# A change to a kernel

A Trainium2 kernel in raw Bass. Each change is traced through the code before it is run; then its result is given, and at the end why.

## The inputs

From the reference program:

~~~python
D_MODEL = 1024
BATCH = 1
SEQ = 512
DEPTH = 1
NSA_HEADS = 8
NSA_KV_GROUPS = 2
NSA_GROUP = NSA_HEADS // NSA_KV_GROUPS
NSA_HEAD_DIM = 64
ROPE_DIM = NSA_HEAD_DIM // 4
ROPE_THETA = 500000.0
CMP_BLOCK = 32
CMP_STRIDE = 16
CMP_HIDDEN = 256
SLC_BLOCK = 64
SLC_TOPK = 16
WINDOW = 512
Q_BLOCK = 128
RET_HEADS = 4
RET_QK_DIM = 128
RET_V_DIM = 256
RET_CHUNK = 128
RET_ROPE_THETA = 10000.0
D_FF = 2816
CONV_WIDTH = 3
EPS = 1e-6
NEG = -1e30
NSA_Q_W = NSA_HEADS * NSA_HEAD_DIM
NSA_KV_W = NSA_KV_GROUPS * NSA_HEAD_DIM
RET_QK_W = RET_HEADS * RET_QK_DIM
RET_V_W = RET_HEADS * RET_V_DIM
IN_SPLITS = (NSA_Q_W, 6 * NSA_KV_W, 3 * NSA_HEADS, RET_QK_W, RET_QK_W, RET_V_W, RET_V_W, 2 * D_MODEL)
IN_PROJ_W = sum(IN_SPLITS)
DEPTH_2 = 2
CHUNK = 64
PLE_DIM = 256
MIX_WIDTH = D_MODEL // 2
POOL_WINDOWS = (2, 4, 8, 16)
POOL_GROUPS = len(POOL_WINDOWS)
POOL_GROUP_DIM = MIX_WIDTH // POOL_GROUPS
ATTN_HEADS = 4
ATTN_HEAD_DIM = MIX_WIDTH // (2 * ATTN_HEADS)
N_BRANCHES = 3
def setup_inputs(seed=0):
    out = dict(first_inputs(seed))
    for name, value in second_inputs(seed + 1).items():
        if name != "x":
            out[name + "_2"] = value
    return out
def setup_inputs(seed=0):
    import zlib
    import numpy as np
    out = dict(_drawn_inputs(seed))
    spreads = {}
    factors = {'cmp_pe_k': 200.0,
     'cmp_pe_v': 8.0,
     'ret_gn_w': 6.121,
     'norm_ffn_w': 2.694,
     'ffn_conv_b': 4.808,
     'lam_k1_2': 5.075,
     'norm_ple_g_2': 3.775}
    for name, (base, spread) in spreads.items():
        noise = np.random.default_rng([zlib.crc32(name.encode()), seed]).standard_normal(out[name].shape)
        drawn = base * np.exp(spread * noise) if base else spread * noise
        out[name] = jnp.asarray(drawn.astype(out[name].dtype))
    for name, factor in factors.items():
        out[name] = (out[name] * factor).astype(out[name].dtype)
    return out
~~~

## The kernel

This version passes the check below. Parts that the changes do not touch are left out, as marked.

~~~python
from contextlib import ExitStack, contextmanager
import numpy as np
import concourse.bass as bass
from concourse import mybir
F32 = mybir.dt.float32
F32R = mybir.dt.float32r
ALU = mybir.AluOpType
ACT = mybir.ActivationFunctionType
AX = mybir.AxisListType
P = 128
S = 512
QT = S // P
D = 1024
# ... lines 14 to 16 left out
UNIT = 8 * P
BLOCK = 2 * UNIT
LO_PARTS = 4
HEADS, KVG, DH = 8, 2, 64
CMP_BLOCK, CMP_STRIDE, CMP_HIDDEN = 32, 16, 256
NCMP = (S - CMP_BLOCK) // CMP_STRIDE + 1
ROPE_DIM, ROPE_THETA = DH // 4, 500000.0
# ... lines 24 to 28 left out
LAYER_HEADS = 4
# ... lines 30 to 32 left out
NSA_UNITS = 20
# ... lines 34 to 65 left out
K_ID, K_ONE, K_BD, K_CAUSAL, K_CHUNK = 0, 128, 256, 384, 512
K_CMPA = 640
K_CMPM = K_CMPA + QT * NCMP
K_CNT = K_CMPM + QT * NCMP
K_N = K_CNT + PH * 16
# ... lines 71 to 76 left out
    def now(self):
        return self.base + self.k
# ... lines 79 to 81 left out
    def up(self, n=1):
        self.k += n
        return n
# ... lines 85 to 95 left out
def build(nc, stream, xT, tab, decay, rope, par1, par2, pT, out):
    ctx = ExitStack()
    with ctx:
        def sb(name, shape, dt=F32):
            return ctx.enter_context(nc.sbuf_tensor(name, shape, dt))
        def sem(name):
            return ctx.enter_context(nc.semaphore(name))
        bank = [ctx.enter_context(nc.psum_tensor(f"bank{i}", [P, S], F32)) for i in range(2)]
        both = ctx.enter_context(nc.psum_tensor("both", [P, 2 * S], F32))
        bank += [both[:, 0:S], both[:, S:2 * S]]
        bank += [ctx.enter_context(nc.psum_tensor(f"bank{i}", [P, S], F32)) for i in range(4, 8)]
        scores = both[:, :].rearrange("p (e s) -> p e s", e=2)
        b_s0, b_s1, b_cmp, b_o, b_r0, b_r1 = bank[2:8]
# ... lines 109 to 114 left out
        y_lo = sb("y_lo", [P, 12, S], F32R)
        h = sb("h", [P, KD, S])
        m = sb("m", [P, KD, S])
        par = sb("par", [P, PAR_N])
        cst = sb("cst", [P, K_N])
        rstd = sb("rstd", [P, S])
        ssum = sb("ssum", [P, S])
        ta = sb("ta", [P, 16 + S])
        tb = sb("tb", [P, 16 + S])
        td = sb("td", [P, 16 + S])
        tile_c = sb("tile_c", [P, S])[:, :]
        prob = sb("prob", [P, 2, S])
        pt = sb("pt", [P, 2, S])
        small = sb("small", [P, 64])
        mix_gain = sb("mix_gain", [P, LAYERS * KD])
        work = sb("work", [P, 9 * S + 288])
        ident = cst[:, K_ID:K_ID + P]
        ones = cst[:, K_ONE:K_ONE + P]
        ones2 = cst[:, K_BD:K_BD + P]
        tile_a, tile_b, tile_d = ta[:, 16:], tb[:, 16:], td[:, 16:]
        eps = small[:, 60:61]
        decay_t = h[:, 0:4, :]
        rope_cn, rope_sn, rope_cr, rope_sr = (h[:, 4 + i, :] for i in range(4))
        def w1(at, n):
            return work[:, at:at + n]
        k_sw = [w1(g * S, S) for g in range(KVG)]
        v_sw = [w1((2 + g) * S, S).rearrange("p (a f) -> p a f", f=P) for g in range(KVG)]
        rv = w1(4 * S, 2 * S).rearrange("p (a f) -> p a f", f=RDV)
        rp = w1(6 * S, 1280)
# ... lines 144 to 159 stand in the diff
                 .rearrange("p (m g c) -> p m g c", g=2, c=NCMP) for i in range(2)]
        xc_lo = [y_lo[:, 2 * i:2 * i + 2, :].rearrange("p a s -> p (a s)")[:, 0:992]
                 .rearrange("p (m g c) -> p m g c", g=2, c=NCMP) for i in range(2)]
# ... lines 163 to 169 stand in the diff
        first_unit_landed = sem("first_unit_landed")
        landed = [sem("block_landed_0"), sem("block_landed_1")]
        hi_done = sem("unit_hi_done")
        lo_done = sem("unit_lo_done")
        unit_done = sem("unit_done")
# ... lines 175 to 181 left out
        hidden_copied = sem("hidden_copied")
# ... lines 183 to 212 left out
        value_rows_copied = sem("value_rows_copied")
        outputs_copied = sem("outputs_copied")
        query_turned = sem("query_turned")
        hidden_ready = sem("hidden_ready")
# ... lines 217 to 222 stand in the diff
        probs_ready = sem("probs_ready")
        probs_transposed = sem("probs_transposed")
        probs_copied = sem("probs_copied")
        values_added = sem("values_added")
# ... lines 227 to 231 left out
        vector_step = sem("vector_step")
# ... lines 233 to 236 left out
        def conv_unit_slot(j):
            return (j // 2) % 2, slice((j % 2) * UNIT, (j % 2 + 1) * UNIT)
# ... lines 239 to 260 left out
        def _(pool):
            def lo_part(u, j, width=UNIT // LO_PARTS):
                s, cols = conv_unit_slot(j)
                pool.wait_ge(hi_done, u + 1)
                for q in range(LO_PARTS):
                    part = slice(cols.start + q * UNIT // LO_PARTS, cols.start + q * UNIT // LO_PARTS + width)
                    pool.tensor_tensor(w_lo[:, s, part], raw[:, s, part], w_hi[:, s, part],
                                       ALU.subtract).then_inc(lo_done, 1)
# ... lines 269 to 303 left out
        def _(act):
            def hi_part(u0, j):
                g4 = u0 + (j // 4) * 4
                j %= 4
                s, cols = conv_unit_slot(j)
# ... lines 309 to 311 left out
                act.activation(w_hi[:, s, cols], raw[:, s, cols], ACT.Copy).then_inc(hi_done, 1)
# ... lines 313 to 319 left out
            ptp, ptr, pv = Count(), Count(), Count()
# ... lines 321 to 330 left out
            def square(k, scale=1.0):
                act.activation(m[:, k, :], h[:, k, :], ACT.Square, scale=scale).then_inc(x_square_ready, 1)
            def operand_hi(k, gain):
                act.activation(a_hi[:, k, :], h[:, k, :], ACT.Copy, scale=gain).then_inc(hi_tile_ready, 1)
            act.dma_start(raw[:, 0, 0:UNIT], stream[0, :, 0:UNIT]).then_inc(first_unit_landed, 16)
            act.dma_start(cst[:, K_ONE:K_BD], tab[:, K_ONE:K_BD]).then_inc(ones_landed, 16)
            act.wait_ge(first_unit_landed, 16)
            act.activation(w_hi[:, 0, 0:UNIT], raw[:, 0, 0:UNIT], ACT.Copy).then_inc(hi_done, 1)
# ... lines 339 to 350 left out
            act.dma_start(cst[:, 0:K_ONE], tab[:, 0:K_ONE]).then_inc(constants_landed, 16)
            act.dma_start(cst[:, K_BD:], tab[:, K_BD:]).then_inc(constants_landed, 16)
# ... lines 353 to 366 left out
            def compress_input(kv, g):
# ... lines 368 to 371 left out
                for par_ in range(2):
                    for half in range(2):
                        src = t16[g * DH:(g + 1) * DH, half:half + NCMP, par_::2]
# ... lines 375 to 377 left out
            def hidden_gelu(kv):
                load_table(ACT.Gelu_apprx_tanh)
                act.wait_ge(hidden_copied, kv + 1)
                rows = hidden_rows[kv][0:KVG * NCMP, 0:CMP_HIDDEN]
                act.activation(rows, rows, ACT.Gelu_apprx_tanh).then_inc(gelu_ready, gelu.up())
            def turn_query(t):
                for g in range(KVG):
                    act.activation(q_turned[g * DH:(g + 1) * DH, :], m[(1 - g) * DH:(2 - g) * DH, t + 3, :],
                                   ACT.Copy).then_inc(query_turned, 1)
            for j in range(1, NSA_UNITS):
# ... lines 388 to 392 left out
                if j == 14:
                    act.wait_ge(to_activate, pre.due())
                    act.activation(gn, gn, ACT.Sigmoid).then_inc(activated, res.up())
                    turn_query(0)
            hidden_gelu(1)
            load_table(ACT.Exp)
            def softmax_step(parts, last_scale):
                act.wait_ge(max_ready, mx.due())
                for n, (dst, src, b) in enumerate(parts):
                    ins = act.activation(dst, src, ACT.Exp, bias=small[:, b:b + 1], scale=last_scale,
                                         accum_out=small[:, b + 4:b + 5])
                ins.then_inc(exp_ready, ex.up())
            def copy_transposed(parts):
                act.wait_ge(values_added, pv.due())
                act.wait_ge(probs_transposed, ptp.due())
                for dst, src in parts:
                    ins = act.activation(dst, src, ACT.Copy)
                ins.then_inc(probs_copied, ptr.up())
            def lower_half():
                act.wait_ge(values_added, pv.now() + 1)
                act.activation(tile_a[0:DH, :], b_o[DH:P, :], ACT.Copy).then_inc(lower_half_copied, 1)
            def output_hi(t):
                act.wait_ge(output_scaled, 4 * t + 4)
                for e in range(2):
                    act.activation(y_hi[:, 2 * t + e, :], rg[:, e, :], ACT.Copy, scale=small[:, 24 + e:25 + e])\
                        .then_inc(output_rounded, 1)
            def value_rows(e, src):
# ... lines 420 to 437 stand in the diff
                    if j == 5:
                        rps.up(3)
                        value_rows(1, b_r1)
                        if t > 0:
                            output_hi(t - 1)
                    if j == 6:
                        rps.up(2)
                        act.wait_ge(product_ready, rps.now())
                        act.activation(rq, b_r0[:, :], ACT.Copy).then_inc(outputs_copied, 1)
                        act.activation(rk, b_r1[:, :], ACT.Copy).then_inc(outputs_copied, 1)
                        rps.up(1)
                    if j == 7 and t < RH - 1:
                        turn_query(t + 1)
# ... lines 451 to 458 stand in the diff
            lower_half()
            act.wait_ge(tables_used, 1)
            act.dma_start(h[:, :, :], xT).then_inc(x_landed, 16)
            act.wait_ge(to_activate, pre.due())
            for half in range(2):
                act.activation(m[:, 4 * half:4 * half + 4, :], m[:, 4 * half:4 * half + 4, :],
# ... lines 465 to 473 left out
            tile_root(rstd[:, :], b_r1[:, :], 1.0 / D)
# ... lines 475 to 482 left out
            for c in FFN_CHUNKS:
                with repeat(act, c // 2, [(pre, 2), (res, 2)]) as b:
                    for j in range(4):
                        ahead(b * 4 + u, j)
                        if j % 2 == 1:
                            act.wait_ge(to_activate, pre.due())
                            act.activation(tile_c, tile_c, ACT.Silu).then_inc(activated, res.up())
# ... lines 490 to 503 left out
            for layer in range(LAYERS):
# ... lines 505 to 512 left out
                act.activation(lam, lam, ACT.Exp).then_inc(activated, res.up())
# ... lines 514 to 544 left out
                for n in range(36):
# ... lines 546 to 562 left out
                    if n == 24:
                        act.dma_start(prob[:, :, :], pT[layer]).then_inc(p_landed, 16)
# ... lines 565 to 585 left out
        def _(pe):
# ... lines 587 to 592 left out
            score, prb, ptp, ptr, pv = (Count() for _ in range(5))
            ofree = Count()
            rin, rps, rfree = Count(), Count(), Count()
            def product(dst, w, rhs_hi, rhs_lo, nk, first=None, start=True, stop=True, ks=None, read=None):
                s, c0 = w
                for k in (range(nk) if ks is None else ks):
                    if first is not None:
                        first(k)
                    cols = slice(c0 + k * P, c0 + (k + 1) * P)
# ... lines 602 to 608 left out
            def unit(u0, j, lag, dsts, rhs, nk, first=None, start=True, stop=True, read=None):
                s, cols = conv_unit_slot(j)
# ... lines 611 to 645 left out
            def first_unit(j, first=None, between=None):
                s, cols = conv_unit_slot(j)
# ... lines 648 to 667 left out
            def hidden_unit(kv, q):
                u = U_HIDDEN[kv][q]
                s, cols = conv_unit_slot(u % 4)
# ... lines 671 to 681 left out
            def hidden_transposes(kv):
                pe.wait_ge(gelu_ready, cx.due())
                for k in range(2):
                    ins = pe.transpose((b_cmp, b_r0)[kv][:, k * 64:k * 64 + KVG * NCMP],
                                       hidden_rows[kv][0:KVG * NCMP, k * P:(k + 1) * P],
                                       ident[0:KVG * NCMP, 0:KVG * NCMP])
                ins.then_inc(transposed, tout.up())
            def compress(kv):
                pe.wait_ge(hidden_ready, kv + 1)
                w2 = par[:, C1_W2 + kv * 128:C1_W2 + (kv + 1) * 128].rearrange("p (k d) -> p k d", d=DH)
                for g in range(KVG):
                    for k in range(2):
                        hc = hid[:, k, g * NCMP:(g + 1) * NCMP]
                        if kv == 0:
                            ins = pe.matmul(b_r0[g * DH:(g + 1) * DH, 0:NCMP], w2[:, k, :], hc,
                                            start=k == 0, stop=k == 1)
                        else:
                            ins = pe.matmul(b_r1[0:NCMP, g * DH:(g + 1) * DH], hc, w2[:, k, :],
                                            start=k == 0, stop=k == 1)
                ins.then_inc(compressed, cp.up())
            for u in range(4, NSA_UNITS - 1):
# ... lines 703 to 708 left out
                if u == 4:
                    pe.wait_ge(constants_landed, 32)
                    result_transposes(0, 2, b_r0, prob[:, 0, :])
                    result_transposes(0, 3, b_cmp, prob[:, 1, :])
                if u == 12:
                    result_transposes(0, U_GATES, b_r0, prob[:, 0, :])
                if u == 14:
                    hidden_transposes(0)
                if u == 16:
                    compress(0)
            pe.wait_ge(hi_done, NSA_UNITS)
            pe.wait_ge(lo_done, NSA_UNITS * LO_PARTS)
            s, cols = conv_unit_slot(NSA_UNITS - 1)
            pe.matmul(b_cmp[:, 64:128], w_hi[:, s, cols.start:cols.start + P], a_hi[:, 0, 0:64],
                      start=True, stop=True).then_inc(unit_done, 1)
            for t in range(RH):
# ... lines 725 to 732 stand in the diff
                def ret_transposes(dst, src):
                    pe.wait_ge(retention_input_ready, rin.due())
                    for a in range(QT):
                        ins = pe.transpose(dst[:, a * P:(a + 1) * P], src[:, a * P:(a + 1) * P], ident)
                    ins.then_inc(product_ready, rps.up())
                def ret_values(e, dst):
                    at = 0
                    for a in range(QT):
                        n = S - a * P
                        ins = pe.matmul(dst[:, a * P:S], rv[:, a, e * P:(e + 1) * P], rp[:, at:at + n],
                                        start=a == 0, stop=a == QT - 1, skip_group_check=True)
                        at += n
                    ins.then_inc(product_ready, rps.up())
                def attention_scores(j):
                    g, i = j // QT, j % QT
# ... lines 748 to 754 stand in the diff
                                        k_sw[g][at, 0:n], start=True, stop=True)
                    ins.then_inc(scores_ready, score.up())
                def attention_transposes(j):
# ... lines 758 to 780 stand in the diff
                        pe.wait_ge(retention_input_ready, rin.due())
                        ret_scores(0, b_r0)
                        ret_scores(1, b_r1)
                    if j == 3:
                        pe.wait_ge(product_read, rfree.due())
                        ret_transposes(b_r0, tile_c)
                        pe.wait_ge(product_read, rfree.due())
                        ret_scores(2, b_r1)
                    if j == 4:
                        pe.wait_ge(value_rows_copied, 2 * t + 1)
                        ret_scores(3, b_r0)
                        pe.wait_ge(product_read, rfree.due())
                        ret_transposes(b_r1, tile_b)
                    if j == 5:
                        pe.wait_ge(product_read, rfree.due())
                        pe.wait_ge(value_rows_copied, 2 * t + 2)
                        ret_values(0, b_r0)
                        ret_values(1, b_r1)
                    if j == 6:
                        pe.wait_ge(outputs_copied, 2 * t + 2)
# ... lines 801 to 809 stand in the diff
                        attention_transposes(j)
                attention_scores(0)
                for j in range(RET_UNITS):
                    unit(u0, j, 2, [bank[j % 2][:, :]], a_op(), 8, lambda k, j=j: beside(j, k))
# ... lines 814 to 823 left out
            def together(u0, ways, late, rhs, nk, first, lags=()):
                hi, lo = rhs
                for part in (range(nk - late), range(nk - late, nk)):
                    for j in range(ways):
                        s, cols = conv_unit_slot(j)
                        if part[0] == 0:
                            pe.wait_ge(lo_done, u0 * LO_PARTS + (j + 1) * LO_PARTS)
                            pe.wait_ge(evac, u0 + (j + 5 - (lags[j] if j < len(lags) else 4)))
                        ins = product(bank4(j), (s, cols.start), hi, lo, nk, first if j == 0 else None,
                                      ks=part)
                        if part[0] > 0:
# ... lines 835 to 843 left out
            pairs(U_YA, YA_UNITS, y_op(8), 4, lambda k: pe.wait_ge(attention_out_rounded, KVG * (k + 1)))
# ... lines 845 to 860 left out
            for layer in range(LAYERS):
# ... lines 862 to 868 left out
                def attention_scores(s):
# ... lines 870 to 873 left out
                    for e, dst in enumerate((b_s0, b_s1)):
                        rows = slice(64 * e, 64 * (e + 1))
# ... lines 876 to 878 left out
                def attention_transposes(s):
                    if s > 0 and s % QT == 0:
                        pe.wait_ge(head_root_ready, layer * LAYER_HEADS + s // QT)
# ... lines 882 to 886 left out
                    ins.then_inc(probs_transposed, ptp.up())
                def attention_values(s):
# ... lines 889 to 894 left out
                    for a in range(i + 1):
                        ins = pe.matmul(b_o[:, i * P:(i + 1) * P], vn[:, hd, a, :],
                                        pt[:, 0, a * P:(a + 1) * P], start=a == 0, stop=a == i,
                                        skip_group_check=True)
# ... lines 899 to 968 left out
        def _(dve):
# ... lines 970 to 993 left out
            def split(at, src):
                V.tensor_copy(y_hi[:, at, :], src).then_inc(vector_step, steps.up())
# ... lines 996 to 1011 left out
            def square_tile(k, last, tmp=tile_a):
# ... lines 1013 to 1015 left out
                if k:
                    ins = V.tensor_tensor(ssum[:, :], ssum[:, :], tmp, ALU.add)
# ... lines 1018 to 1023 left out
            def rms():
                V.wait_ge(root_ready, root.due())
                V.reciprocal(rstd[:, :], rstd[:, :]).then_inc(vector_step, steps.up())
                V.wait_ge(vector_step, steps.now())
            def rope_in(src, u0, j, swap):
                scaled(tile_a, src, u0, j)
                V.sem_inc(wait_placed, 1)
                V.stream_shuffle(tile_b, tile_a, swap).then_inc(vector_step, steps.up())
            def rope_out(dst, cos, sin):
                V.wait_ge(vector_step, steps.now())
                V.tensor_tensor(tile_b, tile_b, sin, ALU.mult).then_inc(vector_step, steps.up())
                V.tensor_tensor(tile_a, tile_a, cos, ALU.mult).then_inc(vector_step, steps.up())
                V.wait_ge(vector_step, steps.now())
                return V.tensor_tensor(dst, tile_a, tile_b, ALU.add)
            V.memset(small[:, :], 0.0).then_inc(vector_step, steps.up())
            V.memset(ta[:, 0:16], 0.0).then_inc(vector_step, steps.up())
# ... lines 1040 to 1046 stand in the diff
            V.wait_ge(to_activate, pre.now())
            V.wait_ge(hi_done, 1)
            V.tensor_tensor(w_lo[:, 0, 0:UNIT], raw[:, 0, 0:UNIT], w_hi[:, 0, 0:UNIT], ALU.subtract)\
                .then_inc(first_lo_done, 1)
            V.wait_ge(first_gain_landed, 16)
            for k in range(KD):
                V.wait_ge(first_hi_ready, k + 1)
                V.scalar_tensor_tensor(out=a_lo[:, k, :], in0=h[:, k, :], scalar=par[:, C1_MIX + k:C1_MIX + k + 1],
                                       in1=a_hi[:, k, :], op0=ALU.mult, op1=ALU.subtract)\
                    .then_inc(a_tile_ready, a_rdy.up())
            for k in range(1, KD):
# ... lines 1058 to 1060 left out
                ins = V.tensor_tensor(ssum[:, :], m[:, 0, :] if k == 1 else ssum[:, :], m[:, k, :], ALU.add)
# ... lines 1062 to 1066 left out
            V.tensor_copy(small[:, 20:21], h[:, 0, 0:1]).then_inc(x_used, 1)
# ... lines 1068 to 1070 left out
            def compress_operand(kv):
# ... lines 1072 to 1074 left out
                V.tensor_tensor(xf, xf, pe_.unsqueeze(2).to_broadcast([P, 16, 2 * NCMP]), ALU.add)\
# ... lines 1076 to 1089 left out
            def hidden_in(kv):
                arrive(0, U_HIDDEN[kv][3])
                V.tensor_copy(hidden_rows[kv][0:KVG * NCMP, 0:CMP_HIDDEN],
                              (b_o, b_r1)[kv][0:KVG * NCMP, 0:CMP_HIDDEN]).then_inc(hidden_copied, 1)
                V.wait_ge(hidden_copied, kv + 1)
# ... lines 1095 to 1104 left out
            def next_query(t):
                V.tensor_copy(qt, m[:, t + 3, :]).then_inc(to_transpose, tin.up())
                V.wait_ge(to_transpose, tin.now())
            def rope_unit(u, dst):
                rope_in(bank4(NSA_BANK[u]), 0, u, SWAP_NSA)
                rope_out(dst, rope_cn, rope_sn).then_inc(vector_step, steps.up())
# ... lines 1111 to 1121 left out
            scaled(prob[:, 0, :], bank4(NSA_BANK[U_GATES]), 0, U_GATES)
# ... lines 1123 to 1127 left out
            V.tensor_copy(gn, b_r0[:, :].rearrange("p (i c) -> p i c", c=P)[:, :, 0:24])\
                .then_inc(to_activate, pre.up())
            V.wait_ge(to_activate, pre.now())
            rope_unit(U_QUERY[2], m[:, 5, :])
            passed(15)
# ... lines 1133 to 1163 stand in the diff
            def row_tile(x, n):
                return x[:, n, :]
            def next_gates(t):
                for g in range(KVG):
                    at = 3 * t + 12 * g
                    V.tensor_copy(gates[:, :, 3 * g:3 * g + 3], gn[:, :, at:at + 3])\
# ... lines 1170 to 1194 stand in the diff
                if j < 2:
                    rope_in(src, u0, j, SWAP_RET)
                elif j in (2, 3):
                    dst = tile_c if j == 2 else tile_b
                    scaled(dst, src, u0, j)
                    V.tensor_copy(small[:, 20:21], dst[:, 0:1])\
                        .then_inc(retention_input_ready, rin.up())
                    V.wait_ge(retention_input_ready, rin.now())
                elif j in (4, 7):
                    scaled(row_tile(m, t * 2 + (j - 4) // 3), src, u0, j)
                else:
                    scaled(rg[:, j - 5, :], src, u0, j)
            p_at = [0, 512, 896, 1152, 1280]
            def decayed(t, a, src):
                n = S - a * P
                V.wait_ge(product_ready, rps.due())
                V.tensor_tensor(rp[:, p_at[a]:p_at[a + 1]], src[:, 0:n], row_tile(decay_t, t)[:, 0:n],
                                ALU.mult).then_inc(product_read, rfree.up())
                V.wait_ge(product_read, rfree.now())
            def attention_out(t, g):
                rows = slice(g * DH, (g + 1) * DH)
                low, out_rows = tile_a[0:DH, :], tile_a[rows, :]
                V.wait_ge(lower_half_copied, 2 * t + g + 1)
                pv.due(4)
# ... lines 1219 to 1224 stand in the diff
                V.tensor_tensor(row_tile(y_lo, t + 8)[rows, :], out_rows, hi, ALU.subtract)\
                    .then_inc(attention_out_rounded, rounded.up())
                V.wait_ge(attention_out_rounded, rounded.now())
            def inverse_root(t, quarter):
                if quarter == 0:
                    V.wait_ge(root_ready, root.due())
                cols = slice(quarter * P, (quarter + 1) * P)
                ins = V.reciprocal(ssum[:, cols], ssum[:, cols])
# ... lines 1233 to 1239 left out
            def output_lo(t):
                V.wait_ge(output_rounded, 2 * t + 2)
                for e in range(2):
                    V.scalar_tensor_tensor(out=y_lo[:, 2 * t + e, :], in0=rg[:, e, :],
                                           scalar=small[:, 24 + e:25 + e], in1=y_hi[:, 2 * t + e, :],
                                           op0=ALU.mult, op1=ALU.subtract).then_inc(y_tile_ready, y_rdy.up())
                V.wait_ge(y_tile_ready, y_rdy.now())
            def outputs_in(t):
                V.wait_ge(outputs_copied, 2 * t + 2)
                rps.due(2)
                V.tensor_tensor(tile_c, rq, rk, ALU.add).then_inc(retention_input_ready, rin.up())
                V.wait_ge(retention_input_ready, rin.now())
            def slot(t, j):
                last = t - 1 if t > 0 else None
                step_maxima(j)
                if j == 7 and t < RH - 1:
                    next_query(t + 1)
                if j > 0 and j != 6:
# ... lines 1258 to 1269 stand in the diff
                    attention_out(t, 0)
                if last is not None and j == 1:
                    V.wait_ge(output_gated, 4 * last + 4)
                if j == 1:
                    rope_out(rq, rope_cr, rope_sr).then_inc(vector_step, steps.up())
                if j == 2:
                    rope_out(rk, rope_cr, rope_sr).then_inc(retention_input_ready, rin.up())
                    V.wait_ge(retention_input_ready, rin.now())
                if j == 3:
                    decayed(t, 0, b_r0)
                    decayed(t, 1, b_r1)
                if last is not None and j < 4:
                    inverse_root(last, j)
                if j == 4:
                    rps.due()
                    decayed(t, 2, b_r1)
                if j == 5:
                    decayed(t, 3, b_r0)
# ... lines 1288 to 1293 left out
                if j == 7:
                    V.wait_ge(product_ready, rps.due())
                    V.tensor_copy(small[:, 24:26], par[:, C1_GN + 2 * t:C1_GN + 2 * t + 2])\
# ... lines 1297 to 1316 left out
            V.tensor_copy(small[:, 21:22], m[:, 7, 0:1]).then_inc(to_activate, pre.up())
# ... lines 1318 to 1320 left out
            V.tensor_copy(small[:, 20:21], rq[:, 0:1]).then_inc(tables_used, 1)
# ... lines 1322 to 1364 left out
            def operand_lo(layer, k, gain):
                V.wait_ge(hi_tile_ready, layer * KD + k + 1)
                V.scalar_tensor_tensor(out=a_lo[:, k, :], in0=h[:, k, :], scalar=gain, in1=a_hi[:, k, :],
                                       op0=ALU.mult, op1=ALU.subtract).then_inc(a_tile_ready, a_rdy.up())
# ... lines 1369 to 1429 left out
            V.tensor_copy(small[:, 20:21], par[:, 0:1]).then_inc(parameters_used, 1)
# ... lines 1431 to 1433 left out
            for layer in range(LAYERS):
# ... lines 1435 to 1451 left out
                V.tensor_scalar(small[:, 18:19], small[:, 17:18], small[:, 16:17], linit,
                                     ALU.subtract, ALU.subtract).then_inc(vector_step, steps.up())
# ... lines 1454 to 1471 left out
                def qk_out(j):
                    x, root_tile = value[j % 2], square[j % 2]
                    V.wait_ge(root_ready, root.due())
                    V.reciprocal(root_tile, root_tile).then_inc(vector_step, steps.up())
# ... lines 1476 to 1485 left out
                def head_inverse(hd, c, parts=2):
                    if c == 0:
                        V.wait_ge(head_root_ready, layer * LAYER_HEADS + hd + 1)
                    cols = slice(c * S // parts, (c + 1) * S // parts)
                    V.reciprocal(ssum[:, cols], ssum[:, cols]).then_inc(vector_step, steps.up())
# ... lines 1491 to 1499 left out
                def step_probs(s):
                    n = (s % QT + 1) * P
                    V.wait_ge(exp_ready, ex.due())
                    V.reciprocal(small[:, 12:14], small[:, 4:6]).then_inc(vector_step, steps.up())
# ... lines 1504 to 1512 left out
                def pooled_out(g):
                    V.wait_ge(product_ready, rps.due())
                    scale = par[:, C2_PSCALE + g:C2_PSCALE + g + 1]
# ... lines 1516 to 1572 left out
                def attention_out():
                    V.wait_ge(values_added, pv.due(4))
                    V.tensor_copy(tile_c, b_o[:, :]).then_inc(attention_out_read, ofree.up())
# ... lines 1576 to 1623 left out
                def late_norm(n):
# ... lines 1625 to 1628 left out
                    if n in (13, 19):
                        cols = slice(n // 19 * (S // 2), (n // 19 + 1) * (S // 2))
                        V.reciprocal(late_tile[:, cols], late_tile[:, cols]).then_inc(vector_step, steps.up())
# ... lines 1632 to 1636 left out
                for n in range(36):
                    br, half, j = n // 12, n // 6 % 2, n % 6
# ... lines 1639 to 1736 left out
                V.tensor_copy(small[:, 20:21], par[:, 0:1]).then_inc(parameters_used, 1)
                V.wait_ge(parameters_used, layer + 2)
def _tables():
# ... lines 1740 to 1745 left out
    half = ROPE_DIM // 2
# ... lines 1747 to 1763 left out
    cst = np.zeros((P, K_N), f)
# ... lines 1765 to 1771 left out
    for i in range(QT):
        seen = CMP_STRIDE * np.arange(NCMP)[None, :] + CMP_BLOCK - 1 <= i * P + q
# ... lines 1774 to 1778 left out
def _unit(w, tiles):
    out = np.zeros((P, 8, P), np.float32)
    for at, (k, n) in enumerate(tiles):
        part = w[k * P:(k + 1) * P, n * P:(n + 1) * P]
# ... lines 1783 to 1788 left out
def _stream(x):
    units = []
    w = x["w_in"][0]
    at = np.cumsum([0, 512, 768, 24, 512, 512, 1024, 1024, 2048])
# ... lines 1793 to 1812 left out
    rows = x["w_nsa_branch"][0].reshape(HEADS, DH, D)
# ... lines 1814 to 1818 left out
    up, down, t0 = x["w_ffn_up"][0], x["w_ffn_down"][0], 0
# ... lines 1820 to 1824 left out
    for i in range(LAYERS):
        w = x["w_in_2"][i]
        a, cx, cb, cc, q, k, v = (w[:, 512 * j:512 * (j + 1)] for j in range(7))
        gates = w[:, 3584:]
# ... lines 1829 to 1881 left out
def kernel(**inputs):
# ... lines 1883 to 1885 left out
    cst, decay, rope = _tables()
# ... lines 1887 to 1898 left out
~~~

## The check

Each version is built for the chip and then run in the instruction-level simulator with its race detector on. The run must end, and the outputs must be finite and agree with the reference within bounds. A version can fail by a data race, a semaphore race, a deadlock, NaN or inf, wrong values, a read of memory that it has not written, or a refusal by the build. The simulator fills memory that was never written with NaN and refuses most reads of bytes that still belong to an earlier tile.

## Change 1, to the kernel above

~~~diff
--- before.py
+++ after.py
@@ -144,16 +144,16 @@
         rg = sb("rg", [P, 2, S])[:, :, :]
         pooled = [rg[:, i, :] for i in range(2)]
         at = 6 * S + 1280
-        kc = w1(at, 32)
         vc = w1(at + 32, P)
         gn = w1(at + 160, QT * 24).rearrange("p (i c) -> p i c", c=24)
         gates = small[:, 28:52].rearrange("p (i c) -> p i c", c=6)
         final_gain, start_gain, start_root = (small[:, 28 + 8 * i:36 + 8 * i] for i in range(3))
         eps_squared = small[:, 61:62]
         hid = w1(at + 256, 128).rearrange("p (k c) -> p k c", c=64)
-        hidden_rows = (tile_c, tile_b)
-        pc = w1(at + 384, 32)
-        ptc = w1(at + 416, P)
+        kc = w1(at + 416, 64)
+        cmp_max, cmp_scale = w1(at + 384, 32), w1(at + 480, 32)
+        cmp_rows = sb("cmp_prob", [P, 2 * S])[:, :]
+        cmp_seen = cmp_rows.rearrange("p (r c) -> p r c", c=32)[:, :, 0:NCMP]
         rq, rk = h[:, 4, :], h[:, 5, :]
         qt, q_turned = tile_d, m[:, 7, :]
         xc_hi = [y_hi[:, 2 * i:2 * i + 2, :].rearrange("p a s -> p (a s)")[:, 0:992]
@@ -163,7 +163,10 @@
         xc = rp[:, 0:992].rearrange("p (m g c) -> p m g c", g=2, c=NCMP)
         qn = w1(0, 4 * S).rearrange("p (h s) -> p h s", s=S)
         kn = w1(4 * S, 4 * S).rearrange("p (h s) -> p h s", s=S)
-        vn = sb("vn", [P, LAYER_HEADS, S])[:, :, :].rearrange("p h (a f) -> p h a f", f=P)
+        vn_rows = sb("vn", [P, LAYER_HEADS, S])[:, :, :]
+        vn = vn_rows.rearrange("p h (a f) -> p h a f", f=P)
+        cmp_turned, cmp_out = vn_rows[:, 2:4, :], vn_rows
+        hidden_rows = (tile_c, vn_rows[:, 0, :])
         gate_tiles = [w1(i * S, S) for i in (0, 1, 4, 5)]
         late_tile = w1(8 * S, S)
         merge_bank = [b_r0, b_r1, bank[0], bank[1]]
@@ -217,6 +220,16 @@
         compressed = sem("compressed")
         compressed_keys_ready = sem("compressed_keys_ready")
         compressed_values_ready = sem("compressed_values_ready")
+        queries_ready = sem("queries_ready")
+        cmp_scores_ready = sem("cmp_scores_ready")
+        cmp_scores_read = sem("cmp_scores_read")
+        cmp_shifted = sem("cmp_shifted")
+        cmp_exp_ready = sem("cmp_exp_ready")
+        cmp_probs_ready = sem("cmp_probs_ready")
+        cmp_transposed = sem("cmp_transposed")
+        cmp_probs_copied = sem("cmp_probs_copied")
+        cmp_values_ready = sem("cmp_values_ready")
+        cmp_out_copied = sem("cmp_out_copied")
         scores_ready = sem("scores_ready")
         max_ready = sem("max_ready")
         exp_ready = sem("exp_ready")
@@ -420,18 +433,30 @@
                 act.wait_ge(product_ready, rps.now())
                 act.activation(rv[:, :, e * P:(e + 1) * P], src[:, :].rearrange("p (a f) -> p a f", f=P),
                                ACT.Copy).then_inc(value_rows_copied, 1)
+            def compressed_branch(j):
+                if j == 1:
+                    act.wait_ge(cmp_shifted, 1)
+                    act.activation(cmp_seen, cmp_seen, ACT.Exp, scale=DH ** -0.5).then_inc(cmp_exp_ready, 1)
+                if j == 2:
+                    act.wait_ge(cmp_transposed, 1)
+                    act.activation(cmp_turned[:, 0, :], b_cmp[:, :], ACT.Copy).then_inc(cmp_probs_copied, 1)
+                    act.activation(cmp_turned[:, 1, :], b_r0[:, :], ACT.Copy).then_inc(cmp_probs_copied, 1)
+                if 3 <= j < 3 + QT:
+                    act.wait_ge(cmp_values_ready, j - 2)
+                    act.activation(cmp_out[:, j - 3, :], b_cmp[:, :], ACT.Copy).then_inc(cmp_out_copied, 1)
             rps = Count()
             for t in range(RH):
                 u0 = t * RET_UNITS + U_RET
                 for j in range(RET_UNITS):
                     i = j % QT
                     n = (i + 1) * P
-                    softmax_step([(pc[:, 0:NCMP], b_cmp[:, 0:NCMP], 0),
-                                  (prob[:, 0, 0:n], b_s0[:, 0:n], 1),
-                                  (prob[:, 1, 0:n], b_s1[:, 0:n], 2)], DH ** -0.5)
+                    softmax_step([(prob[:, 0, 0:n], b_s0[:, 0:n], 0),
+                                  (prob[:, 1, 0:n], b_s1[:, 0:n], 1)], DH ** -0.5)
                     if j == 4 or j == 0 and t > 0:
                         lower_half()
                     ahead(u0, j)
+                    if t == 0:
+                        compressed_branch(j)
                     if j == 4:
                         rps.up(3)
                         value_rows(0, b_r0)
@@ -451,8 +476,7 @@
                     if j == 7:
                         act.wait_ge(evac, u0 + 11)
                         act.activation(rg, rg, ACT.Silu).then_inc(activated, res.up())
-                    copy_transposed([(pt[:, :, 0:n], scores[:, :, 0:n]),
-                                     (ptc[0:NCMP, :], b_cmp[0:NCMP, 0:P])])
+                    copy_transposed([(pt[:, :, 0:n], scores[:, :, 0:n])])
                     if j == 7:
                         tile_root(ssum[:, :], b_r1[:, :], 1.0 / RDV)
                         load_table(ACT.Exp)
@@ -725,8 +749,6 @@
                 u0 = t * RET_UNITS + U_RET
                 pe.wait_ge(to_transpose, tin.due())
                 pe.wait_ge(query_turned, KVG * (t + 1))
-                if t == 0:
-                    pe.wait_ge(compressed_keys_ready, 1)
                 def ret_scores(a, dst):
                     pe.matmul(dst[:, 0:S - a * P], rk[:, a * P:(a + 1) * P], rq[:, a * P:S],
                                      start=True, stop=True).then_inc(product_ready, rps.up())
@@ -748,7 +770,6 @@
                     n = (i + 1) * P
                     rows = slice(g * DH, (g + 1) * DH)
                     cols = slice(i * P, (i + 1) * P)
-                    pe.matmul(b_cmp[:, 0:NCMP], qt[rows, cols], kc[rows, 0:NCMP], start=True, stop=True)
                     for half, dst in enumerate((b_s0, b_s1)):
                         at = slice(half * DH, (half + 1) * DH)
                         ins = pe.matmul(dst[:, 0:n], (q_turned if half != g else qt)[at, cols],
@@ -758,23 +779,18 @@
                     pe.wait_ge(probs_ready, prb.due())
                     for a in range(j % QT + 1):
                         pe.transpose(b_s0[:, a * P:(a + 1) * P], prob[:, 0, a * P:(a + 1) * P], ident)
-                        pe.transpose(b_s1[:, a * P:(a + 1) * P], prob[:, 1, a * P:(a + 1) * P], ident)
-                    pe.transpose(b_cmp[0:NCMP, 0:P], pc[:, 0:NCMP], ident)\
-                        .then_inc(probs_transposed, ptp.up())
+                        ins = pe.transpose(b_s1[:, a * P:(a + 1) * P], prob[:, 1, a * P:(a + 1) * P], ident)
+                    ins.then_inc(probs_transposed, ptp.up())
                 def attention_values(j):
                     g, i = j // QT, j % QT
-                    if (t, j) == (0, 0):
-                        pe.wait_ge(compressed_values_ready, 1)
                     if i == 0:
                         pe.wait_ge(attention_out_read, ofree.due())
                     col = slice(i * P, (i + 1) * P)
-                    pe.matmul(b_o[0:DH, col], vc[:, g * DH:(g + 1) * DH], ptc, start=True, stop=False,
-                              skip_group_check=True)
                     for a in range(i + 1):
                         for half in range(2):
                             rows = slice(half * DH, (half + 1) * DH)
                             ins = pe.matmul(b_o[rows, col], v_sw[g][:, a, rows], pt[:, half, a * P:(a + 1) * P],
-                                            start=half == 1 and a == 0, stop=a == i, skip_group_check=True)
+                                            start=a == 0, stop=a == i, skip_group_check=True)
                     ins.then_inc(values_added, pv.up())
                 def retention_products(j):
                     if j == 2:
@@ -801,9 +817,43 @@
                         pe.wait_ge(retention_input_ready, rin.due())
                         pe.matmul(b_r0[:, :], ones, tile_c, start=True, stop=True)\
                             .then_inc(product_ready, rps.up())
+                def compressed_branch(j):
+                    if j == 0:
+                        pe.wait_ge(compressed_keys_ready, 1)
+                        pe.wait_ge(queries_ready, 1)
+                        pe.wait_ge(hidden_copied, 2)
+                        for i in range(QT):
+                            for q in range(QT):
+                                c0 = i % 2 * 256 + q * 64
+                                ins = pe.matmul((b_r0, b_r1)[i // 2][:, c0:c0 + 64],
+                                                m[:, q + 3, i * P:(i + 1) * P], kc, start=True, stop=True)
+                            if i % 2 == 1:
+                                ins.then_inc(cmp_scores_ready, 1)
+                    if j == 2:
+                        pe.wait_ge(cmp_probs_ready, 1)
+                        for pair, dst in enumerate((b_cmp, b_r0)):
+                            for i in range(QT):
+                                c0 = i * 256 + pair * P
+                                ins = pe.transpose(dst[:, i * P:(i + 1) * P], cmp_rows[:, c0:c0 + P], ident)
+                        ins.then_inc(cmp_transposed, 1)
+                    if 3 <= j < 3 + QT:
+                        q = j - 3
+                        if q == 0:
+                            pe.wait_ge(cmp_probs_copied, 2)
+                            pe.wait_ge(compressed_values_ready, 1)
+                        else:
+                            pe.wait_ge(cmp_out_copied, q)
+                        rows = slice(q % 2 * DH, (q % 2 + 1) * DH)
+                        pe.matmul(b_cmp[:, :], vc[rows, :], cmp_turned[rows, q // 2, :], start=True, stop=True)\
+                            .then_inc(cmp_values_ready, 1)
                 def beside(j, k):
-                    if (t, j) == (0, 0) and k in (2, 5):
-                        (hidden_transposes if k == 2 else compress)(1)
+                    if t == 0 and k == 1:
+                        compressed_branch(j)
+                    if (t, j) == (0, 1) and k == 2:
+                        pe.wait_ge(cmp_scores_read, 2)
+                        hidden_transposes(1)
+                    if (t, j) == (0, 1) and k == 5:
+                        compress(1)
                     if k == 3 and j > 2:
                         retention_products(j - 1)
                     if k == (5 if j % QT > 1 else 6):
@@ -1040,7 +1090,9 @@
             V.memset(tb[:, 0:16], 0.0).then_inc(vector_step, steps.up())
             V.memset(td[:, 0:16], 0.0).then_inc(vector_step, steps.up())
             V.memset(vc, 0.0).then_inc(vector_step, steps.up())
-            V.memset(ptc, 0.0).then_inc(vector_step, steps.up())
+            V.memset(kc, 0.0).then_inc(vector_step, steps.up())
+            V.memset(cmp_rows.rearrange("p (r c) -> p r c", c=32)[:, :, NCMP:32], 0.0)\
+                .then_inc(vector_step, steps.up())
             V.wait_ge(vector_step, steps.now())
             V.memset(eps_squared, EPS * EPS).then_inc(vector_step, steps.up())
             V.memset(eps, EPS).then_inc(to_activate, pre.up())
@@ -1133,31 +1185,25 @@
             hidden_out(0)
             rope_in(bank4(NSA_BANK[U_QUERY[3]]), 0, U_QUERY[3], SWAP_NSA)
             V.wait_ge(compressed, cp.due())
-            V.tensor_copy(kc[:, 0:NCMP], b_r0[:, 0:NCMP]).then_inc(compressed_keys_ready, 1)
-            rope_out(m[:, 6, :], rope_cn, rope_sn).then_inc(vector_step, steps.up())
+            V.tensor_copy(kc[0:DH, 0:NCMP], b_r0[0:DH, 0:NCMP]).then_inc(vector_step, steps.up())
+            V.tensor_copy(kc[DH:P, 32:32 + NCMP], b_r0[DH:P, 0:NCMP]).then_inc(compressed_keys_ready, 1)
+            rope_out(m[:, 6, :], rope_cn, rope_sn).then_inc(queries_ready, 1)
+            V.wait_ge(queries_ready, 1)
             for u in (17, 18, 19):
                 passed(u)
             hidden_in(1)
             V.wait_ge(activated, res.due())
-            def maxima(i, mask, scale, cmp=0):
+            def maxima(i, mask, scale):
                 n = (i + 1) * P
                 V.wait_ge(scores_ready, score.due())
                 diag = scores[:, :, i * P:n]
                 V.tensor_tensor(diag, diag, mask.unsqueeze(1).to_broadcast([P, 2, P]), ALU.add)\
                     .then_inc(vector_step, steps.up())
-                if cmp:
-                    V.tensor_tensor(b_cmp[:, 0:NCMP], b_cmp[:, 0:NCMP],
-                                    cst[:, K_CMPA + i * NCMP:K_CMPA + (i + 1) * NCMP], ALU.add)\
-                        .then_inc(vector_step, steps.up())
-                V.wait_ge(vector_step, steps.now())
-                V.tensor_reduce(small[:, 8 + cmp:10 + cmp], scores[:, :, 0:n], AX.X, ALU.max)\
+                V.wait_ge(vector_step, steps.now())
+                V.tensor_reduce(small[:, 8:10], scores[:, :, 0:n], AX.X, ALU.max)\
                     .then_inc(vector_step, steps.up())
-                if cmp:
-                    V.tensor_reduce(small[:, 8:9], b_cmp[:, 0:NCMP], AX.X, ALU.max)\
-                        .then_inc(vector_step, steps.up())
-                V.wait_ge(vector_step, steps.now())
-                b = 2 + cmp
-                V.tensor_scalar(small[:, 0:b], small[:, 8:8 + b], -scale, None, ALU.mult)\
+                V.wait_ge(vector_step, steps.now())
+                V.tensor_scalar(small[:, 0:2], small[:, 8:10], -scale, None, ALU.mult)\
                     .then_inc(max_ready, mx.up())
                 V.wait_ge(max_ready, mx.now())
             causal = cst[:, K_CAUSAL:K_CAUSAL + P]
@@ -1170,25 +1216,56 @@
                         .then_inc(vector_step, steps.up())
                 V.wait_ge(vector_step, steps.now())
             def step_maxima(j):
-                maxima(j % QT, causal, DH ** -0.5, cmp=1)
+                maxima(j % QT, causal, DH ** -0.5)
             def step_probs(t, j):
                 g, i = j // QT, j % QT
                 n = (i + 1) * P
                 V.wait_ge(exp_ready, ex.due())
-                V.reciprocal(small[:, 12:15], small[:, 4:7]).then_inc(vector_step, steps.up())
-                V.wait_ge(vector_step, steps.now())
-                gate = [gates[:, i, 3 * g + b:3 * g + b + 1] for b in range(3)]
-                V.scalar_tensor_tensor(out=pc[:, 0:NCMP], in0=pc[:, 0:NCMP], scalar=small[:, 12:13],
-                                       in1=cst[:, K_CMPM + i * NCMP:K_CMPM + (i + 1) * NCMP],
-                                       op0=ALU.mult, op1=ALU.mult).then_inc(vector_step, steps.up())
-                V.tensor_scalar(prob[:, 0, 0:n], prob[:, 0, 0:n], small[:, 13:14], gate[1],
+                V.reciprocal(small[:, 12:14], small[:, 4:6]).then_inc(vector_step, steps.up())
+                V.wait_ge(vector_step, steps.now())
+                gate = [gates[:, i, 3 * g + b:3 * g + b + 1] for b in (1, 2)]
+                V.tensor_scalar(prob[:, 0, 0:n], prob[:, 0, 0:n], small[:, 12:13], gate[0],
                                 ALU.mult, ALU.mult).then_inc(vector_step, steps.up())
-                V.wait_ge(vector_step, steps.now() - 1)
-                V.tensor_scalar(pc[:, 0:NCMP], pc[:, 0:NCMP], gate[0], None, ALU.mult)\
-                    .then_inc(vector_step, steps.up())
-                V.tensor_scalar(prob[:, 1, 0:n], prob[:, 1, 0:n], small[:, 14:15], gate[2],
+                V.wait_ge(vector_step, steps.now())
+                V.tensor_scalar(prob[:, 1, 0:n], prob[:, 1, 0:n], small[:, 13:14], gate[1],
                                 ALU.mult, ALU.mult).then_inc(probs_ready, prb.up())
                 V.wait_ge(probs_ready, prb.now())
+            def compressed_shift():
+                for half, src in enumerate((b_r0, b_r1)):
+                    V.wait_ge(cmp_scores_ready, half + 1)
+                    for o in range(2):
+                        i = 2 * half + o
+                        seen = cst[:, K_CMPA + i * NCMP:K_CMPA + (i + 1) * NCMP]
+                        x = src[:, o * 256:(o + 1) * 256].rearrange("p (r c) -> p r c", c=32)[:, :, 0:NCMP]
+                        ins = V.tensor_tensor(cmp_seen[:, 8 * i:8 * i + 8, :], x,
+                                              seen.unsqueeze(1).to_broadcast([P, 8, NCMP]), ALU.add)
+                        if o == 0:
+                            ins.then_inc(vector_step, steps.up())
+                            V.wait_ge(vector_step, steps.now())
+                    ins.then_inc(cmp_scores_read, 1)
+                V.wait_ge(cmp_scores_read, 2)
+                V.tensor_reduce(cmp_max, cmp_seen, AX.X, ALU.max).then_inc(vector_step, steps.up())
+                V.wait_ge(vector_step, steps.now())
+                V.tensor_tensor(cmp_seen, cmp_seen, cmp_max.unsqueeze(2).to_broadcast([P, 32, NCMP]),
+                                ALU.subtract).then_inc(cmp_shifted, 1)
+            def compressed_probs():
+                V.wait_ge(cmp_exp_ready, 1)
+                V.tensor_reduce(cmp_max, cmp_seen, AX.X, ALU.add).then_inc(vector_step, steps.up())
+                V.wait_ge(vector_step, steps.now())
+                V.reciprocal(cmp_max, cmp_max).then_inc(vector_step, steps.up())
+                V.wait_ge(vector_step, steps.now())
+                for i in range(QT):
+                    c0 = K_CMPM + i * NCMP
+                    V.tensor_scalar(cmp_scale[:, 8 * i:8 * i + 8], cmp_max[:, 8 * i:8 * i + 8],
+                                    cst[:, c0:c0 + 1], None, ALU.mult).then_inc(vector_step, steps.up())
+                V.wait_ge(vector_step, steps.now())
+                for g in range(KVG):
+                    gate = gn[:, :, 12 * g:12 * g + 12].rearrange("p i (q b) -> p i q b", b=3)[:, :, :, 0]
+                    part = cmp_scale.rearrange("p (i q g) -> p i q g", q=QT, g=KVG)[:, :, :, g]
+                    V.tensor_tensor(part, part, gate, ALU.mult).then_inc(vector_step, steps.up())
+                V.wait_ge(vector_step, steps.now())
+                V.tensor_tensor(cmp_seen, cmp_seen, cmp_scale.unsqueeze(2).to_broadcast([P, 32, NCMP]),
+                                ALU.mult).then_inc(cmp_probs_ready, 1)
             def unit_in(t, j):
                 u0 = t * RET_UNITS + U_RET
                 src = bank[j % 2][:, :]
@@ -1219,6 +1296,10 @@
                 V.tensor_tensor(out_rows, b_o[0:DH, :], low, ALU.add)\
                     .then_inc(attention_out_read, ofree.up())
                 V.wait_ge(attention_out_read, ofree.now())
+                V.wait_ge(cmp_out_copied, t + 1)
+                V.tensor_tensor(out_rows, out_rows, cmp_out[rows, t, :], ALU.add)\
+                    .then_inc(vector_step, steps.up())
+                V.wait_ge(vector_step, steps.now())
                 hi = row_tile(y_hi, t + 8)[rows, :]
                 V.tensor_copy(hi, out_rows).then_inc(vector_step, steps.up())
                 V.wait_ge(vector_step, steps.now())
@@ -1258,12 +1339,20 @@
                     unit_in(t, j - 1)
                 elif j == 0 and last is not None:
                     unit_in(last, 7)
-                if (t, j) == (0, 0):
+                if (t, j) == (0, 1):
                     hidden_out(1)
                 step_probs(t, j)
                 if (t, j) == (0, 0):
+                    compressed_shift()
+                if (t, j) == (0, 1):
+                    compressed_probs()
                     V.wait_ge(compressed, cp.due())
-                    V.tensor_copy(vc[0:NCMP, :], b_r1[0:NCMP, 0:P]).then_inc(compressed_values_ready, 1)
+                    for q in range(2 * KVG):
+                        cols = slice(q % KVG * DH, (q % KVG + 1) * DH)
+                        ins = V.tensor_copy(vc[32 * q:32 * q + NCMP, cols], b_r1[0:NCMP, cols])
+                        if q < 2 * KVG - 1:
+                            ins.then_inc(vector_step, steps.up())
+                    ins.then_inc(compressed_values_ready, 1)
                 if last is not None and j == 0:
                     attention_out(last, 1)
                 if j == 4:
~~~

### Trace

1. Hunks in order.
 - Allocation: `kc` moves to at+416 (64 wide), `cmp_max` at+384, `cmp_scale` at+480. New 1024-column `cmp_rows`. `hidden_rows[1]`, `cmp_turned` and `cmp_out` are laid over `vn_rows`.
 - Ten semaphores are added.
 - ACT: `compressed_branch` at t=0, two-part softmax, one-part transposed copy.
 - PE: start wait on `compressed_keys_ready` removed, per-step compressed products removed, `compressed_branch` added, `hidden_transposes(1)` and `compress(1)` moved to unit 1.
 - DVE: memsets, block-diagonal `kc`, `maxima` without cmp, `compressed_shift`, `compressed_probs`, four `vc` copies, an add in `attention_out`.

2. Addresses. at = 3072+1280 = 4352. `vc` is 4384..4512, `gn` 4512..4608, `hid` 4608..4736, `cmp_max` 4736..4768, `kc` 4768..4832, `cmp_scale` 4832..4864. `work` has 4896 columns, so nothing overlaps or overruns.

3. Does `cmp_rows` fit? It adds 4096 bytes a partition. `PAR_N`, `PH` and six allocations are left out, so the total cannot be formed. This remains a small open risk.

4. Layout of the scores. For i, q the output column is `i % 2 * 256 + q * 64`. `kc` has group 0 in rows 0..63, columns 0..30, and group 1 in rows 64..127, columns 32..62, zeros elsewhere from the memset. Row r = 8i+2q+g of `cmp_rows` is therefore head q+4g, the head `next_gates` picks with `3 * t + 12 * g`. The eight products per bank each start and stop on disjoint columns. A later start clears only bits, not data.

5. Softmax values. An unseen entry holds about -1e30, so after subtracting the max it gives exp 0. A row that sees nothing gives exp(0)=1, sum 31: finite. It is then scaled by the first mask column `cst[:, c0:c0+1]`. Is one column enough? In `seen`, block 0 is seen whenever any block is. A per-column mask and an any-seen mask agree there, and unseen columns are already zero. How K_CMPM is filled is left out, but both natural readings give the same result.

6. Unwritten bytes. Column 31 of each 32 is memset and never rewritten, since `cmp_seen` stops at NCMP. The transposes read all 128 columns, all written. `vc` is memset whole; copies fill rows 0..30, 32..62, 64..94, 96..126. Those are starts at 0/32/64/96 with 31 partitions. Row 32(2(q%2)+g)+c matches the transposed partition, and output rows are g*64+d, as `cmp_out[rows, t, :]` reads.

7. Banks `b_r0`, `b_r1` at unit 0. The scores overwrite `b_r0` (last read by the `kc` copies) and `b_r1` (read by `hidden_in(1)`). PE waits `compressed_keys_ready` 1 and `hidden_copied` 2. The first `kc` copy increments only `vector_step`, but `rope_out` waits for it before `queries_ready`, which PE also awaits.

8. Unit 1. `pe.wait_ge(cmp_scores_read, 2)` precedes `hidden_transposes(1)` into `b_r0`. `compress(1)` waits `hidden_ready` 2 and writes `b_r1`, whose scores are read by then. `hidden_rows[1]` now sits in `vn_rows` row 0, away from `tile_b`, which the retention rope uses meanwhile.

9. Unit 2 transposes go to `b_cmp` and `b_r0`. `hidden_out(1)` had read `b_r0` before `hidden_ready` 2. ACT copies both after `cmp_transposed`. `retention_products(2)` runs in unit 3 at k=3, while k=1 there has waited `cmp_probs_copied` 2 and `compressed_values_ready` 1. This frees `b_r0` and `b_r1` first.

10. The overlay `cmp_turned` = rows 2,3 against `cmp_out` = rows 0..3. q=0,1 read row 2; q=2,3 read row 3. ACT writes row 2 after `cmp_values_ready` 3 and row 3 after 4, past every reader. Row 0 is written after value product 1, later in PE order than the hidden transposes; the Trainium skill's tensor engine page says matmuls complete in program order. `b_cmp` is reused only after `pe.wait_ge(cmp_out_copied, q)`.

11. Do the first three `vc` copies reach PE's wait? They increment `vector_step`, and only the fourth increments `compressed_values_ready`. They are on one queue, which the skill's PSUM page calls strict FIFO. That alone states issue order, though a completion of the fourth with an earlier one outstanding has no support either. `softmax_step` signals several ACT writes through the last one in the same way, which is suggestive for ACT only. A modest doubt stays.

12. Cycle search. DVE slot 0: `step_probs`, then `compressed_shift`, which needs PE unit 0 k=1, which needs only pre-loop DVE work. Slot 1: maxima needs the second scores. `hidden_out(1)` needs PE unit 1 k=2, whose wait was met in slot 0. `step_probs` needs ACT's exp. `compressed_probs` needs ACT j=1, which waits `cmp_shifted` from slot 0. `compressed` needs PE k=5, which waits `hidden_out(1)`, already issued. PE k=6 needs `probs_ready` 2, issued before `compressed_probs`. No cycle.

13. Later trips. Unit 2: ACT j=2 has issued its exp and `ahead` before waiting `cmp_transposed`; PE needs `cmp_probs_ready` from slot 1. Units 3..6 alternate value product and copy. `attention_out(0, 0)` in slot 4 waits `cmp_out_copied` 1 from ACT j=3; t=3 waits 4, reached at j=6 of t=0. No cycle appears.

14. The queries `m[:, 3..6]` are read in unit 0. `unit_in` writes m rows 0,1 at t=0 and reaches row 3 at t=1, j=7, after `cmp_scores_read`. The DVE add in `attention_out` has both inputs starting at `rows`, so in the same quadrant.

15. Reduced maxima. `small[:, 0:2]` comes from 8:10, biases are 0 and 1, accumulators 4 and 5, reciprocals 12:14 from 4:6, gates b=1,2. All agree. In `attention_values` each half starts at a==0 in its own quadrants; the removed `vc` product had started half 0, and `start=a == 0` now does.

16. The removed start wait. PE previously waited `compressed_keys_ready` before `attention_scores(0)` wrote `b_s0`, `b_s1`. DVE reads `bank4(NSA_BANK[U_QUERY[3]])` just before that increment. If that bank is one of the scores' banks, the waits left at the start of t=0 are `pe.wait_ge(to_transpose, tin.due())`, set by `next_query(0)`, and `pe.wait_ge(query_turned, KVG * (t + 1))`; either helps only if its signal comes after that read. The placement of that call and NSA_BANK are left out. No printed line shows a failure, so it cannot carry a verdict.

17. Weighing. No fault follows from a printed line. The riskiest new access is the `cmp_out` overlay on `cmp_turned`, closed by `act.wait_ge(cmp_values_ready, j - 2)`. Open points are the removed wait (a race), the space for `cmp_rows` (a refusal) and step 11's modest doubt. The forecast is that the version passes.

Verdict before the run: it passes the check (chance of passing: 74 in 100).

### Result

The version passed the check. It also gave the right result on a Trainium2 chip.

## Why change 1 passed

A near version failed with a data race:

~~~text
RaceCondition: Single-core race (core 0)
WRITE(tb) without proper synchronization with prior op READ(tb) which is DVE instruction #76, but this WRITE is only synchronized with DVE instructions through #75.
Prior Instruction I-13046 : DVE TensorTensor wait:S[vector_step]>=45 out=[dt.float32@m_set+3072:[[4096, 128], [1, 512]]] in=[dt.float32@ta_set+16:[[528, 128], [1, 512]], dt.float32@tb_set+16:[[528, 128], [1, 512]]] op=AluOpType.add  update:S[queries_ready]++1
Current Instruction I-13055 : DVE TensorCopy wait:S[unit_done]>=23 out=[dt.float32@tb_set+16:[[528, 62], [1, 256]]] in=[dt.float32@bank7_set:[[512, 62], [1, 256]]]  update:S[hidden_copied]++1
~~~

From that version to this one:

~~~diff
--- before.py
+++ after.py
@@ -151,5 +151,4 @@
         eps_squared = small[:, 61:62]
         hid = w1(at + 256, 128).rearrange("p (k c) -> p k c", c=64)
-        hidden_rows = (tile_c, tile_b)
         kc = w1(at + 416, 64)
         cmp_max, cmp_scale = w1(at + 384, 32), w1(at + 480, 32)
@@ -168,4 +167,5 @@
         vn = vn_rows.rearrange("p h (a f) -> p h a f", f=P)
         cmp_turned, cmp_out = vn_rows[:, 2:4, :], vn_rows
+        hidden_rows = (tile_c, vn_rows[:, 0, :])
         gate_tiles = [w1(i * S, S) for i in (0, 1, 4, 5)]
         late_tile = w1(8 * S, S)
@@ -1189,4 +1189,5 @@
             V.tensor_copy(kc[DH:P, 32:32 + NCMP], b_r0[DH:P, 0:NCMP]).then_inc(compressed_keys_ready, 1)
             rope_out(m[:, 6, :], rope_cn, rope_sn).then_inc(queries_ready, 1)
+            V.wait_ge(queries_ready, 1)
             for u in (17, 18, 19):
                 passed(u)
~~~

The easiest place to break was `tile_b`. `rope_out(m[:, 6, :], rope_cn, rope_sn)` now signals `queries_ready` instead of `vector_step`, and its final add still reads `tb`.

In the near version `hidden_rows` was `(tile_c, tile_b)`, and the Vector engine had no wait on `queries_ready`. I-13046, the add, reads `tb_set+16` and updates `queries_ready`. I-13055, the copy in `hidden_in(1)`, writes `tb_set+16` from bank7; the wait printed on it is on `unit_done`. The message gives the rule: the write was synchronized with DVE instructions only through #75, and the read is #76. A semaphore that only PE waits on does not by itself give the Vector engine's own later write any order.

Two edits remove the pair. `V.wait_ge(queries_ready, 1)` stands before `hidden_in(1)`, and `hidden_rows = (tile_c, vn_rows[:, 0, :])` takes the copy out of `tb`. Each alone would likely clear this message (not run).

The second edit does more. `hidden_transposes(1)` now runs in unit 1, while slot 1's `rope_in` shuffles into `tile_b`, so hidden rows kept there would likely meet that write (not run). The new home is safe: ACT writes row 0 as `cmp_out` only after `act.wait_ge(cmp_values_ready, j - 2)`, and that product follows the hidden transposes on PE.

The trace in hindsight. The forecast was right. Step 8 closed half of the real risk: the hidden rows are "away from `tile_b`, which the retention rope uses meanwhile". No step examined the Vector wait on `queries_ready` or the last read of `tile_b` before `hidden_in(1)`, which is the near version's fault.

No printed value was misstated. Step 3's "six allocations are left out" rests on a guess: six lines are left out there, with unknown contents. Steps 5 and 16 also rested on left-out lines.

The pass settles, for the simulator, the space for `cmp_rows`, the removed `compressed_keys_ready` wait, and step 11's doubt about the first three `vc` copies. The separate chip run gave the right result; it does not prove those orders.

To carry over. When an instruction's completion signal is moved to a new semaphore, check that its own engine still waits for it before overwriting the tile it read; when a consumer is moved later, check that its input's buffer is not reused in between.
